# A change to a kernel

A Trainium2 kernel in raw Bass. Each change is traced through the code before it is run; then its result is given, and at the end why.

## The inputs

From the reference program:

~~~python
D_MODEL = 2048
BATCH = 1
SEQ = 256
DEPTH = 1
HEAD_DIM = 64
N_Q_HEADS = 16
N_KV_HEADS = 4
ATTN_WIDTH = N_Q_HEADS * HEAD_DIM
KV_WIDTH = N_KV_HEADS * HEAD_DIM
WINDOW = 128
BLOCK = 128
RWKV_HEAD = 64
N_RWKV_HEADS = 16
RWKV_WIDTH = N_RWKV_HEADS * RWKV_HEAD
DECAY_LORA = 64
AAA_LORA = 64
MV_LORA = 32
GATE_LORA = 160
RWKV_GN_EPS = 64e-5
ATTN_COLS = ATTN_WIDTH + 2 * KV_WIDTH
SHIFT_WIDTH = 3 * RWKV_WIDTH + DECAY_LORA + AAA_LORA + GATE_LORA
IN_WIDTH = ATTN_COLS + SHIFT_WIDTH + 2 * D_MODEL
N_GROUPS = 4
EXPERTS_PER_GROUP = 8
N_EXPERTS = N_GROUPS * EXPERTS_PER_GROUP
TOP_K = 2
EXPERT_HIDDEN = D_MODEL // 4
MOE_BLOCK = 128
NORM_EPS = 1e-5
kernel_name = "hybrid_swa_rwkv7_hmoe"
~~~

The reference program's inputs, by name, type and shape:

~~~text
x: float32 [1, 256, 2048]
attn_norm_w: float32 [1, 2048]
w_in: float32 [1, 2048, 8992]
shift_mix: float32 [1, 3360]
attn_sinks: float32 [1, 16]
rwkv_w0: float32 [1, 1024]
rwkv_w_up: float32 [1, 64, 1024]
rwkv_a0: float32 [1, 1024]
rwkv_a_up: float32 [1, 64, 1024]
rwkv_g_up: float32 [1, 160, 1024]
rwkv_k_k: float32 [1, 1024]
rwkv_k_a: float32 [1, 1024]
rwkv_r_k: float32 [1, 16, 64]
rwkv_ln_w: float32 [1, 1024]
rwkv_ln_b: float32 [1, 1024]
vres_down: float32 [0, 2048, 32]
vres_mix: float32 [0, 32]
vres_up: float32 [0, 32, 1024]
vres_v0: float32 [0, 1024]
w_branch_a: float32 [1, 1024, 2048]
w_branch_b: float32 [1, 1024, 2048]
w_out: float32 [1, 2048, 2048]
ffn_norm_w: float32 [1, 2048]
router_group_w: float32 [1, 2048, 4]
router_group_b: float32 [1, 4]
router_expert_w: float32 [1, 2048, 32]
router_expert_b: float32 [1, 32]
expert_w_gate: float32 [1, 32, 2048, 512]
expert_w_up: float32 [1, 32, 2048, 512]
expert_w_down: float32 [1, 32, 512, 2048]
final_norm_w: float32 [2048]
~~~

## The kernel

This version passes the check below. Parts that the changes do not touch are left out, as marked.

~~~python
import concourse.bass as bass
from concourse import mybir
from contextlib import ExitStack
F32 = mybir.dt.float32
F32R = mybir.dt.float32r
I32 = mybir.dt.int32
ALU = mybir.AluOpType
ACT = mybir.ActivationFunctionType
AX = mybir.AxisListType
P = 128
TOK = 256
TT = TOK // P
D = 2048
KT = D // P
# ... lines 15 to 18 left out
HALVES = 2
# ... lines 20 to 30 left out
LORA_W = 2 * LORA + GLORA
GA0 = LORA0 + LORA_W
# ... lines 33 to 37 left out
SLOT = 4096
RING = 4
# ... lines 40 to 43 left out
_at = 0
for _name, _n in VEC_ROWS:
# ... lines 46 to 51 left out
_at = 0
for _name, _n in CONST_COLS:
# ... lines 54 to 56 left out
def constants():
# ... lines 58 to 73 left out
    lv = [(t < x) & (t // (2 * b) == x // (2 * b)) & (t // b != x // b) for b in (1, 2, 4, 8, 16, 32)]
# ... lines 75 to 101 left out
def hybrid_layer(nc, a, out):
    with ExitStack() as ctx:
# ... lines 104 to 106 left out
        def S(name):
            if name not in sems:
                sems[name] = ctx.enter_context(nc.semaphore(name))
            return sems[name]
        ring = sb("ring", [P, RING, SLOT])
# ... lines 112 to 130 left out
        ps = ctx.enter_context(nc.psum_tensor("ps", [P, 8, 512], F32))
        def over(stack, name, shape, dt=F32R):
            return stack.enter_context(nc.sbuf_tensor(name, shape, dt))
        with ExitStack() as early:
            over(early, "below_w", [P, 15104], F32)
            w3 = [over(early, f"w_{x}", [P, 3, 1024]) for x in ("hi", "lo")]
            w1 = [over(early, f"w4_{x}", [P, 1, 1024]) for x in ("hi", "lo")]
# ... lines 138 to 143 stand in the diff
            n_hi, n_lo = (over(late, f"n_{x}", [P, KT, TOK]) for x in ("hi", "lo"))
            over(late, "below_v", [P, 25344 - 20480], F32)
            v3 = [over(late, f"v_{x}", [P, 3, 1024]) for x in ("hi", "lo")]
        arena = sb("arena", [P, 17152 + 15360])
        def C(name, n=None, at=0):
            w = dict(CONST_COLS)[name]
# ... lines 150 to 154 left out
        def A(at, n):
            return arena[:, at:at + n]
# ... lines 157 to 160 left out
        HT, ZB, LZ0, LW0, AT0, T0 = 0, 4096, 10240, 11008, 15104, 17152
        hT = A(HT, 4096).rearrange("p (k t) -> p k t", k=KT)
        zT = A(ZB, 6144).rearrange("p (c t) -> p c t", c=24)
        lz = A(LZ0, 768).rearrange("p (c t) -> p c t", c=3)
        wua, g1w, g2w, w0row = (A(LW0 + 1024 * i, 1024) for i in range(4))
# ... lines 166 to 173 stand in the diff
        probsT = U(2, 2).rearrange("p (b h q) -> p b h q", b=2, h=8)
        qT = U(4, 2).rearrange("p (c t) -> p c t", c=8)
        kTa = A(T0 + 6144, 512).rearrange("p (c t) -> p c t", c=2)
        vA = A(T0 + 6656, 512).rearrange("p (a c) -> p a c", a=TT)
        gates = [[A(8192 + 1024 * (2 * b + g), 1024).rearrange("p (a n) -> p a n", a=TT) for g in range(2)] for b in range(2)]
# ... lines 179 to 185 stand in the diff
        YS = A(27392, 512)
        GC, UC = A(27904, 512), A(28416, 512)
        OH = A(28928, 256)
        OHW = A(29184, 256)
        CTB = A(29440, 256)
        SGT = A(29696, 128)
        HIDT = A(29824, 128)
# ... lines 193 to 200 left out
        def cols(c0, half, w):
            return w_in[:, c0:c0 + w].rearrange("(k p) n -> p k n", p=P)[:, 8 * half:8 * half + 8, :]
        def slot(n, w=512):
            return ring[:, n % RING, 0:8 * w].rearrange("p (k n) -> p k n", k=8)
        def pieces(b):
            return [(w1[x][:, 0, :] if b == 3 else w3[x][:, b, :]) for x in range(2)]
        def hf(x, k, t0=0, n=TOK):
            return (h_hi, h_lo)[x][:, k, t0:t0 + n]
# ... lines 209 to 212 left out
        PRODUCTS = ((0, 0), (0, 1), (1, 0))
        UZ, UQ, UL, UM, UO = 48, 24, 6, 32, 32
        GD = 3
        UG = 8 * GD
        UX = UQ + UL + UG
# ... lines 218 to 239 left out
        def v_piece(x):
            c = x // 4
            s = c % RING if x < UM else c % 2
            return s, ring[:, s, 1024 * (x % 4):1024 * (x % 4) + 1024]
        def q_buffer(x):
            return x % 3, 4 + UZ + x - 2 if x >= 3 else 4 + UZ - 4 + x + 1
        NZ = 0
# ... lines 247 to 258 stand in the diff
                return A(12288 if p else 0, EW)
            return ring[:, 2:4, :].rearrange("p s n -> p (s n)") if p == 1 else ring[:, 0:2, :].rearrange("p s n -> p (s n)")
        def second_up(i):
            return FW if i == 0 else place(4)[:, 2048 * (i - 1):2048 * i]
        assert NM % RING == 0 and NO % RING == 0
# ... lines 264 to 274 left out
        def _(sp):
            def load(n, dst, src, turn=0, per=0):
                if per or n >= RING:
                    sp.wait_ge(S("chunk_used"), turn * per + (n - RING + 1))
                sp.dma_start(dst, src).then_inc(S(f"slot_full{n % RING}"), 16)
            xv = a["x"][0].rearrange("(a p) d -> p a d", p=P)
            sp.dma_start(cst[:, 0:256], a["consts"][:, 0:256]).then_inc(S("ident_in"), 16)
            for t in range(TT):
                sp.dma_start(x_raw[:, t, :], xv[:, t, :]).then_inc(S(f"x_in{t}"), 16)
            zc = w_in.rearrange("(k p) n -> p k n", p=P)
            for c in range(4):
                load(NZ + c, slot(NZ + c), cols(Z0 + 512 * (c // 2), c % 2, 512))
            with sp.Fori(1, 3) as i:
                for c in range(4):
                    b, h = divmod(c, 2)
                    load(NZ + c, slot(NZ + c), zc[:, 8 * h:8 * h + 8, bass.ds(i * RW + (Z0 + 512 * b), 512)], turn=i, per=4)
            for c in range(6):
# ... lines 292 to 303 stand in the diff
                        sp.dma_start(rw[:, :, o:o + n], a[key][0].rearrange("(k p) n -> p k n", p=P)).then_inc(S("rw_in"), 16)
            wo = a["w_out"][0].rearrange("(k p) n -> p k n", p=P)
            eg = a["expert_w_gate"][0].rearrange("e (p k) h -> p e (k h)", p=P)
            eu = a["expert_w_up"][0].rearrange("e (p k) h -> p e (k h)", p=P)
            ed = a["expert_w_down"][0].rearrange("e (p k) n -> p e (k n)", p=P)
            for c in range(8):
                sp.wait_ge(S("chunk_used"), NM + 5 + c if c < 2 else NO + c - 1)
                sp.dma_start(ring[:, c % 2, :].rearrange("p (k n) -> p k n", k=8),
                             wo[:, 8 * (c % 2):8 * (c % 2) + 8, 512 * (c // 2):512 * (c // 2) + 512])\
                    .then_inc(S(f"slot_full{c % 2}"), 16)
                if 2 <= c < 6:
                    if c == 2:
                        sp.wait_ge(S("v_used"), UM)
                    if c == 4:
                        sp.wait_ge(S("chunk_used"), NO)
                    w = eg if c < 4 else eu
                    sp.dma_start(place(c // 2 - 1)[:, SLOT * (c % 2):SLOT * (c % 2) + SLOT], w[:, 0, SLOT * (c % 2):SLOT * (c % 2) + SLOT])\
                        .then_inc(S(f"place{c // 2 - 1}"), 16)
            def uload(i, expert, last_group=False):
                w = (eg, eu, ed)[i % 3][:, bass.ds(expert, 1), :].rearrange("p e n -> p (e n)")
                if last_group and i >= UPG - 3:
                    for ev, o, n in zip((("place1", "slot_full2"), ("slot_full0", "slot_full1", "up_last"),
                                         ("place3", "down_third", "down_last"))[i - UPG + 3],
                                        (0, SLOT, SLOT + 2048), (SLOT, 2048 if i >= UPG - 2 else SLOT, 2048)):
                        sp.dma_start(place(i)[:, o:o + n], w[:, o:o + n]).then_inc(S(ev), 16)
                else:
                    sp.dma_start(place(i), w).then_inc(S(f"place{i % 4}"), 16)
            for h in range(2):
                sp.wait_ge(S("chunk_used"), NE - 1 + h)
                sp.dma_start(place(2)[:, SLOT * h:SLOT * h + SLOT], ed[:, 0, SLOT * h:SLOT * h + SLOT]).then_inc(S("place2"), 16)
            sp.wait_ge(S("v_used"), UM + UO)
            uload(3, 1)
            sp.wait_ge(S("lg_ps"), 1)
            sp.dma_start(second_up(0), eu[:, 1, 0:2048]).then_inc(S("place0"), 16)
            for r in range(1, 4):
                sp.wait_ge(S("g0_rows"), r)
                sp.dma_start(second_up(r), eu[:, 1, 2048 * r:2048 * r + 2048]).then_inc(S("place0"), 16)
            for i in range(5, UPG):
                sp.wait_ge(S("unit_used"), i - 3)
                uload(i, i // 3)
            with sp.Fori(1, GROUPS - 1) as g:
                experts = [sp.snap(g * GE + j) for j in range(GE)]
                for i in range(UPG):
                    sp.wait_ge(S("unit_used"), g * UPG + (i - 3))
                    uload(i, experts[i // 3])
            for i in range(UPG):
                sp.wait_ge(S("unit_used"), (GROUPS - 1) * UPG + (i - 3))
                uload(i, NEXP - GE + i // 3, True)
            def store_out(turn):
                for n in range(2 * TT):
                    t, h = divmod(n, 2)
                    sp.wait_ge(S("fin"), 2 * TT * turn + n + 1)
# ... lines 356 to 358 left out
            over = sp.value_load(flag[0:1, 0:1], min_val=0, max_val=1)
            store_out(0)
            sp.wait_ge(S("stored"), 32 * TT)
            with sp.If(over > 0):
                sp.wait_ge(S("unit_used"), UPG * GROUPS)
                with sp.Fori(0, NEXP) as e:
                    sp.wait_ge(S("fb_dn_ps"), e * 2 + 1)
                    for s in range(4):
                        w = (eg if s < 2 else eu)[:, bass.ds(e, 1), SLOT * (s % 2):SLOT * (s % 2) + SLOT]
                        sp.dma_start(ring[:, s, :], w.rearrange("p e n -> p (e n)")).then_inc(S("fb_up_in"), 16)
                    sp.wait_ge(S("fb_up_used"), e + 1)
# ... lines 370 to 374 left out
                sp.wait_ge(S("stored"), 64 * TT)
        @block.gpsimd
        def _(pool):
# ... lines 378 to 380 left out
            for dst, src in ((sink[:, :], a["attn_sinks"][0].partition_broadcast(P)), (wua[0:64, :], a["rwkv_w_up"][0]),
                             (wua[64:128, :], a["rwkv_a_up"][0]), (g1w[:, :], a["rwkv_g_up"][0, 0:128, :]),
                             (g2w[0:32, :], a["rwkv_g_up"][0, 128:160, :]), (w0row[0:1, :], a["rwkv_w0"]),
                             (rbias[:, 0:4], a["router_group_b"][0].partition_broadcast(P)),
# ... lines 385 to 391 stand in the diff
                        pool.wait_ge(S("v1_ps"), 10 * hh + 2 * (lv - 1))
# ... lines 393 to 398 stand in the diff
            for nb in range(4):
                if nb == 2:
                    pool.dma_start(x_sb[:, :, :], a["x"][0].rearrange("(a p) d -> p a d", p=P)).then_inc(S("x2_in"), 16)
# ... lines 402 to 409 left out
        def _(pe):
            mm = nc.tensor.matmul
            def full(n, turn=0, per=0):
                pe.wait_ge(S(f"slot_full{n % RING}"), turn * (16 * per // RING) + 16 * (n // RING + 1))
# ... lines 414 to 442 left out
            def unit(buf, out, ks, start, stop):
                hi, lo = pieces(buf)
# ... lines 445 to 460 left out
            for x in range(UQ):
# ... lines 462 to 479 left out
                last.then_inc(S("w_used"), 1)
            pe.wait_ge(S("qk_done"), 8)
            for y in range(UL):
                h, t = divmod(y, 3)
                m = (128, 128, 32)[t]
                pe.wait_ge(S("w_lo"), UZ + UQ + y + 1)
                hi, lo = pieces(q_buffer(UQ + y)[0])
# ... lines 487 to 490 left out
                last.then_inc(S("w_used"), 1)
            for y in range(UG):
# ... lines 493 to 495 left out
                pe.wait_ge(S("w_lo"), UZ + UQ + UL + y + 1)
                hi, lo = pieces(q_buffer(UQ + UL + y)[0])
                for t in range(TT):
                    for i in range(2):
                        for p, (w, v) in enumerate(PRODUCTS):
# ... lines 501 to 523 stand in the diff
            pe.wait_ge(S("qk_done"), 10)
            pe.wait_ge(S("va_done"), 2)
            pe.wait_ge(S("gate_out"), 4)
            for u in range(4):
                n, hg = divmod(u, 2)
                if u:
                    pe.wait_ge(S("pv_done"), u)
                for j in range(4):
                    for hp in range(2):
                        r = slice(64 * hp, 64 * hp + 64)
# ... lines 534 to 540 stand in the diff
                for kb in range(n + 1):
# ... lines 542 to 548 stand in the diff
                    kv = 2 * hg + hp
                    o = ps[64 * (j % 2):64 * (j % 2) + 64, 0, 128 * (2 * hp + j // 2):128 * (2 * hp + j // 2) + 128]
# ... lines 551 to 557 stand in the diff
            pairs = [(cp, hp, ci, j) for ci in range(2) for j in range(4) for hp in range(2) for cp in range(2)]
# ... lines 559 to 564 left out
            for hh in range(HALVES):
# ... lines 566 to 575 left out
                for j in range(HJ):
                    t = j // 2
                    if j % 2 == 0:
                        wl = mm(ps[:, t, :], lz[0:64, 0, 128 * t:128 * t + 128], wua[0:64, hc:hc + 512], start=True, stop=False)
                    else:
                        wl = mm(ps[:, t, :], C("ones")[0:1, :], w0row[0:1, hc:hc + 512], start=False, stop=True)
                    al = mm(ps[:, 2 + j // 2, 256 * (j % 2):256 * (j % 2) + 256],
# ... lines 583 to 589 stand in the diff
                        for cp in range(2):
# ... lines 591 to 597 left out
                pe.wait_ge(S("a_done"), hh + 1)
# ... lines 599 to 617 stand in the diff
                for cp, hp, ci, j in pairs:
# ... lines 619 to 624 left out
                for cp, hp, ci, j in pairs:
                    r, q, c = slice(64 * hp, 64 * hp + 64), slice(64 * cp, 64 * cp + 64), 2 * ci + cp
# ... lines 627 to 633 stand in the diff
                    r, q, c = slice(64 * hp, 64 * hp + 64), slice(64 * cp, 64 * cp + 64), 2 * ci + cp
# ... lines 635 to 637 left out
                for cp, hp, ci, j in pairs:
                    r = slice(64 * hp, 64 * hp + 64)
# ... lines 640 to 646 stand in the diff
                        last = tp(ps[:, ci, 128 * j:128 * j + 128], BT[:, j, 128 * ci:128 * ci + 128])
# ... lines 648 to 659 left out
                for lv in range(1, 6):
                    pe.wait_ge(S("ltm_done"), 5 * hh + lv)
                    pe.wait_ge(S("x_done"), 10 * hh + 2 * lv)
                    for cp, hp, ci, j in pairs:
                        q = slice(64 * cp, 64 * cp + 64)
                        last = mm(ps[across(cp, hp), hp, 256 * ci + 64 * j:256 * ci + 64 * j + 64], blk(U(6), hp, ci, j)[q],
# ... lines 666 to 672 stand in the diff
                    pe.wait_ge(S("v1_done"), 10 * hh + 2 * lv)
                    pe.wait_ge(S("xt_done"), 12 * hh + 2 * lv)
                    if lv < 5:
# ... lines 676 to 681 left out
                    for hp in range(2):
                        for cp, ci, j in quads:
                            w = across(cp, hp)
# ... lines 685 to 700 stand in the diff
                def nA(hp, ci, j):
# ... lines 702 to 706 left out
                for cp, hp, ci, j in pairs:
# ... lines 708 to 720 stand in the diff
                    y = ps[across(cp, hp), hp, o]
# ... lines 722 to 729 left out
                for c in (1, 2):
                    ci, cp = divmod(c, 2)
                    if c > 1:
                        pe.wait_ge(S("s_done"), 2 * hh + c - 1)
                    for j in range(HJ):
                        for hp in range(2):
                            r = slice(64 * hp, 64 * hp + 64)
                            o = 512 * cp + 256 * ci + 64 * j
# ... lines 738 to 744 stand in the diff
                    for j in range(HJ):
                        for hp in range(2):
                            r = slice(64 * hp, 64 * hp + 64)
# ... lines 748 to 754 stand in the diff
                    mm(o, g1w[:, hc + 128 * j:hc + 128 * j + 128], lz[:, 1, :], start=True, stop=False)
# ... lines 756 to 758 left out
                for j in range(HJ):
                    for ci in range(2):
# ... lines 761 to 769 stand in the diff
                        for p, (w, x) in enumerate(PRODUCTS):
# ... lines 771 to 857 left out
            def experts(g, first, last_group):
# ... lines 859 to 876 left out
                for j in range(GE):
# ... lines 878 to 888 left out
                    if new:
                        gate_rows(0, 3).then_inc(S("g0_rows"), 1)
                        pe.wait_ge(S("g0_rows"), 4)
                        pe.sem_inc(S("unit_used"), 1)
                    else:
                        landed(3 * j)
                        pe.wait_ge(S("gc_done"), g * 4 + j)
# ... lines 896 to 902 stand in the diff
                        first_scatter()
                    def up_wave(i):
                        if last_expert and i != 1:
                            ev, count = (("slot_full0", SLOT_LOADS), None, ("slot_full1", SLOT_LOADS), ("up_last", 0))[i]
                            pe.wait_ge(S(ev), count + 16)
# ... lines 908 to 971 left out
            over = pe.value_load(flag[0:1, 0:1], min_val=0, max_val=1)
# ... lines 973 to 1005 left out
        def _(act):
# ... lines 1007 to 1076 left out
            def lora_out(t):
                m = (128, 128, 32)[t]
                act.wait_ge(S("z_done"), 4 + 24)
                act.wait_ge(S("w_used"), 4 + UZ + UQ + 3 + t + 1)
                f(zs[0:m, t, :], ps[0:m, 4 + t, TOK:2 * TOK], ACT.Copy).then_inc(S("z_rest"), 1)
                act.wait_ge(S("zs_done"), 5 + 24 + t + 1)
                f(lz[0:m, t, :], zs[0:m, t, :], ACT.Copy, scale=omm[0:m, t:t + 1]).then_inc(S("za_done"), 1)
            gate_tile = [0]
            def gate_out():
                q = gate_tile[0]
                gate_tile[0] += 1
                b, t = divmod(q, 2)
# ... lines 1089 to 1095 stand in the diff
                    .then_inc(S("gate_out"), 1)
                act.wait_ge(S("gate_out"), q + 1)
                act.dma_start(gate_d[:, t, 512 * b:512 * b + 512], gtmp[:, t, :]).then_inc(S(f"gate_stored{t}"), 16)
            for x in range(UX + LAG):
                if x < UX:
                    n, src, shape = q_piece(x)
                    if x % 4 == 0 and x < UQ or x in (UQ, UQ + 3) or x >= UQ + UL and (x - UQ - UL) % 4 == 0:
                        act.wait_ge(S(f"slot_full{n % RING}"), 16 * (n // RING + 1))
                    buf, used = q_buffer(x)
                    act.wait_ge(S("w_used"), used)
                    f(shape(pieces(buf)[0]), src, ACT.Copy).then_inc(S("w_hi"), 1)
# ... lines 1107 to 1111 left out
                elif e == UQ - 1:
                    act.wait_ge(S("w_used"), 4 + UZ + UQ)
                    for t in range(TT):
                        f(vA[:, t, :], ps[:, 2 + t, 0:KV_W], ACT.Copy, scale=rstd[:, 4 + t:5 + t]).then_inc(S("va_done"), 1)
                elif UQ + 3 <= e < UQ + UL:
                    lora_out(e - UQ - 3)
                elif e >= UQ + UL and (e - UQ - UL) % 8 == 7:
# ... lines 1119 to 1121 left out
                    gate_out()
# ... lines 1123 to 1126 left out
            def v_hi(y):
# ... lines 1128 to 1154 stand in the diff
                act.wait_ge(S("half_ps"), half_at("a", hh))
                for j in range(HJ):
                    last = f(U(5)[:, 256 * j:256 * j + 256], ps[:, 2 + j // 2, 256 * (j % 2):256 * (j % 2) + 256],
                             ACT.Sigmoid, bias=vec("a0", HJ * hh + j))
# ... lines 1159 to 1166 stand in the diff
                    for dst, w, sgn in ((8, 0, 1.0), (9, 0, -1.0), (10, 1, 1.0)):
# ... lines 1168 to 1173 stand in the diff
                def blocks(ap, w):
# ... lines 1175 to 1186 stand in the diff
                f(U(4, 2).rearrange("p (g x) -> p g x", g=16)[:, :, 0:64],
                  ps[:, 2:4, :].rearrange("p b (g x) -> p (b g) x", g=8), ACT.Copy).then_inc(S("mv_done"), 1)
                for lv in range(1, 6):
                    for hp in range(2):
                        act.wait_ge(S("v1_ps"), 10 * hh + 2 * (lv - 1) + hp + 1)
                        if lv > 1:
                            act.wait_ge(S("wt_ps"), 10 * hh + 2 * (lv - 2) + hp + 1)
# ... lines 1194 to 1214 stand in the diff
                    f(m_hi[:, 0:4, :], yT[:, 0:4, :], ACT.Copy).then_inc(S("m_hi_done"), 1)
                    v_hi(1)
                    v_hi(2)
            act.wait_ge(S("y_done"), HALVES)
            assert gate_tile[0] == 16
            f(m_hi[:, 4:8, :], yT[:, 4:8, :], ACT.Copy).then_inc(S("m_hi_done"), 1)
            def n_hi_out(nb):
                for t in range(TT):
                    o, i = n_block(nb, t)
                    act.wait_ge(S("mtr_ps"), TT * nb + t + 1)
                    f(n_hi[o], i, ACT.Copy).then_inc(S("n_hi_done"), 1)
# ... lines 1226 to 1258 left out
            over = act.value_load(flag[0:1, 0:1], min_val=0, max_val=1)
# ... lines 1260 to 1307 left out
        def _(dve):
# ... lines 1309 to 1332 left out
            dve.sem_inc(S("w_used"), 4)
# ... lines 1334 to 1379 left out
            def z_lo(x, i):
                n, src = z_piece(x)
                hi, lo = (o.rearrange("p (k n) -> p k n", k=8) for o in pieces(x % 4))
                dve.wait_ge(S("w_hi"), i * 16 + (x + 1))
                v.tensor_tensor(lo, src, hi.bitcast(F32), ALU.subtract).then_inc(S("w_lo"), 1)
                if x % 4 == 3:
                    dve.wait_ge(S("w_lo"), i * 16 + (x + 1))
                    dve.sem_inc(S("chunk_used"), 1)
# ... lines 1388 to 1430 left out
            for x in range(UX + LAG):
                if x < UX:
                    n, src, shape = q_piece(x)
                    hi, lo = (shape(o) for o in pieces(q_buffer(x)[0]))
                    dve.wait_ge(S("w_hi"), UZ + x + 1)
                    v.tensor_tensor(lo, src, hi.bitcast(F32), ALU.subtract).then_inc(S("w_lo"), 1)
                    if x % 4 == 3 and x < UQ or x in (UQ + 2, UQ + 5) or x >= UQ + UL and (x - UQ - UL) % 4 == 3:
                        dve.wait_ge(S("w_lo"), UZ + x + 1)
                        dve.sem_inc(S("chunk_used"), 1)
# ... lines 1440 to 1451 left out
            for u in range(4):
                n, hg = divmod(u, 2)
                w = 128 * (n + 1)
                sc = ps[:, 0:4, :].rearrange("p b (j k) -> p (b j) k", j=2)
# ... lines 1456 to 1474 left out
            def v_lo(y):
                hi, lo = late_pieces(y % 3)
# ... lines 1477 to 1480 left out
                    dve.sem_inc(S("chunk_used"), 1)
# ... lines 1482 to 1484 left out
            for hh in range(HALVES):
# ... lines 1486 to 1533 left out
                mt = ps[:, 0:4, :].rearrange("p b (g w x) -> p (b g) w x", g=4, w=2)
# ... lines 1535 to 1588 left out
                v.tensor_tensor(g16(U(5)), g16(Y), rep(gn[:, 0, :], 64), ALU.subtract).then_inc(S("yc_done"), 1)
# ... lines 1590 to 1752 left out
            over = dve.value_load(flag[0:1, 0:1], min_val=0, max_val=1)
# ... lines 1754 to 1848 left out
def kernel(**inputs):
# ... lines 1850 to 1858 left out
    for key, arr in arrays.items():
        aps[key[3:]] = nc.dram_tensor(key, arr.shape, _mybir.dt.from_np(arr.dtype), kind="ExternalInput").ap()
# ... lines 1861 to 1864 left out
~~~

## The check

Each version is built for the chip and then run in the instruction-level simulator with its race detector on. The run must end, and the outputs must be finite and agree with the reference within bounds. A version can fail by a data race, a semaphore race, a deadlock, NaN or inf, wrong values, a read of memory that it has not written, or a refusal by the build. The simulator fills memory that was never written with NaN and refuses most reads of bytes that still belong to an earlier tile. The race detector takes semaphore waits and drains, with what follows from them, as order. Queue order serves between TensorE's matmuls and transposes, except in the row-tile case below; on another engine it does not order a compute instruction's write after an earlier compute instruction's read, whatever the distance. It also counts as data races, when nothing orders them, two engines on one PSUM bank and 32-partition quadrant, reads included; two matmuls from different row tiles of one tiling mode into one bank and quadrant; and two Pool instructions in which different Q7 cores both read or both write the same 16 partitions, the cores being counted from each operand's start partition. A wait on an engine's compute instruction covers its earlier compute instructions. Most reads of SBUF or PSUM bytes last written under another tensor's name are refused, padding included.

## Change 1, to the kernel above

~~~diff
--- before.py
+++ after.py
@@ -138,6 +138,8 @@
             over(early, "below_h", [P, 1024], F32)
             h2 = over(early, "h_both", [P, KT, 2, TOK])
             h_hi, h_lo = (h2[:, :, x, :] for x in range(2))
+        with ExitStack() as mid:
+            f4 = [over(mid, f"f_{x}", [P, 4, 512]) for x in ("hi", "lo")]
         with ExitStack() as late:
             m_hi, m_lo = (over(late, f"m_{x}", [P, KT, TOK]) for x in ("hi", "lo"))
             over(late, "below_n", [P, 4096], F32)
@@ -166,8 +168,10 @@
         attnT = A(AT0, 2048).rearrange("p (c t) -> p c t", c=8)
         yT = zT[:, 16:24, :]
         def U(i, n=1):
+            if i >= 7:
+                return ring[:, 2:4, :].rearrange("p s n -> p (s n)")[:, 1024 * (i - 7):1024 * (i - 7 + n)]
             return A(T0 + 1024 * i, 1024 * n)
-        x_sb = U(4, 4).rearrange("p (a d) -> p a d", a=TT)
+        x_sb = A(T0 + 4096, 4096).rearrange("p (a d) -> p a d", a=TT)
         x_raw = A(ZB, 4096).rearrange("p (a d) -> p a d", a=TT)
         junk = U(0, 4).rearrange("p (a d) -> p a d", a=TT)
         probs = U(0, 2).rearrange("p (h k) -> p h k", h=8)
@@ -179,7 +183,7 @@
         hfn = A(8192, 4096).rearrange("p (a d) -> p a d", a=TT)
         fout = A(0, 4096).rearrange("p (a d) -> p a d", a=TT)
         hfT = A(8192, 4096).rearrange("p (k t) -> p k t", k=KT)
-        rw = U(14)[:, 0:576].rearrange("p (k n) -> p k n", k=KT)
+        rw = A(T0 + 14336, 576).rearrange("p (k n) -> p k n", k=KT)
         junk3 = A(20480, 512)
         sspart = rs[:, 1100:1108]
         XS = A(25344, 2048).rearrange("p (k s) -> p k s", k=KT)
@@ -247,12 +251,45 @@
         NQ = NZ + 12
         NL = NQ + 6
         NG = NL + 2
+        NF = NG + 2 * GD
         NM = NG + 16
         NO = NM + 8
         NE = NO + 8
+        UF = (8 - GD) * KT
+        F0 = UZ + UX
         UPG = 3 * GE
         EW = 2 * SLOT
-        SLOT_LOADS = 16 * (NO // RING + 4)
+        def slot_of(n):
+            return n % RING if n < NF else (n - NF) % 2 if n < NM else (n - NM) % RING
+        def landed_by(n):
+            return 16 * sum(slot_of(i) == slot_of(n) for i in range(n + 1))
+        SLOT_LOADS = landed_by(NM + 4) + 64
+        SLOT2_LOADS = landed_by(NM + 6)
+        FILL_U = ((13, 2, 1), (13, 2, 1), (22, 3, 1), (22, 3, 1))
+        FILL_H = (dict(wl=1, ks=1, vtr=3, bon=12, l=3, mt=1, v1=(1, 1, 1, 1, 1), ua=2, s=1, yy=6, end=7),
+                  dict(wl=1, ks=1, vtr=3, bon=10, l=3, mt=1, v1=(1, 1, 1, 1, 1), ua=2, s=1, yy=5, end=0))
+        FILLS, _n = {}, 0
+        for _u, _row in enumerate(FILL_U):
+            for _at, _c in zip(("sc", "pt", "pv"), _row):
+                FILLS[_u, _at] = (_n, _n + _c)
+                _n += _c
+        for _hh, _row in enumerate(FILL_H):
+            for _at in ("wl", "ks", "vtr", "bon", "l", "mt"):
+                FILLS[f"h{_hh}", _at] = (_n, _n + _row[_at])
+                _n += _row[_at]
+            for _lv in range(1, 6):
+                FILLS[f"h{_hh}", f"v{_lv}"] = (_n, _n + _row["v1"][_lv - 1])
+                _n += _row["v1"][_lv - 1]
+            for _at, _c in (("ua", _row["ua"]), ("s1", _row["s"]), ("s2", _row["s"]), ("yy", _row["yy"]), ("end", _row["end"])):
+                FILLS[f"h{_hh}", _at] = (_n, _n + _c)
+                _n += _c
+        assert _n == 2 * UF, _n
+        def f_src(y):
+            return ring[:, slot_of(NF + y // 8), 512 * (y % 8):512 * (y % 8) + 512]
+        def f_pieces(y):
+            return [f4[x][:, y % 4, :] for x in range(2)]
+        def pieces_after(key):
+            return min(UF, FILLS[key][1] // 2 + 4)
         def place(n):
             p = n % 4
             if p % 2 == (p > 1):
@@ -292,12 +329,21 @@
                 load(NQ + c, slot(NQ + c), cols(512 * (c // 2), c % 2, 512))
             for h in range(2):
                 load(NL + h, slot(NL + h, LORA_W), cols(LORA0, h, LORA_W))
-            for c in range(16):
+            for c in range(2 * GD):
                 load(NG + c, slot(NG + c), cols(GA0 + 512 * (c // 2), c % 2, 512))
+            for c in range(2 * GD, 16):
+                n = NG + c
+                sp.wait_ge(S("chunk_used"), NF - 1 + (c - 2 * GD) if c < 2 * GD + 2 else n - 1)
+                sp.dma_start(ring[:, slot_of(n), :].rearrange("p (k n) -> p k n", k=8), cols(GA0 + 512 * (c // 2), c % 2, 512))\
+                    .then_inc(S(f"slot_full{slot_of(n)}"), 16)
             wa = a["w_branch_a"][0].rearrange("(k p) n -> p k n", p=P)
             wb = a["w_branch_b"][0].rearrange("(k p) n -> p k n", p=P)
             for c in range(8):
-                load(NM + c, slot(NM + c), (wa, wb)[c % 2][:, :, 512 * (c // 2):512 * (c // 2) + 512])
+                if c == 2:
+                    sp.wait_ge(S("yc_done"), HALVES)
+                sp.wait_ge(S("chunk_used"), NM - 1 + c if c < 2 else NM if c < 4 else NM + c - 3)
+                sp.dma_start(ring[:, c % RING, :].rearrange("p (k n) -> p k n", k=8),
+                             (wa, wb)[c % 2][:, :, 512 * (c // 2):512 * (c // 2) + 512]).then_inc(S(f"slot_full{c % RING}"), 16)
                 if c == 4:
                     sp.wait_ge(S("y_done"), HALVES)
                     for o, n, key in ((0, 4, "router_group_w"), (4, 32, "router_expert_w")):
@@ -385,7 +431,18 @@
                              (rbias[:, 4:36], a["router_expert_b"][0].partition_broadcast(P))):
                 pool.dma_start(dst, src).then_inc(S("small_in"), 16)
             pool.wait_ge(S("const_in"), 16)
+            f_at = [0]
+            def f_lo(upto):
+                for y in range(f_at[0], max(upto, f_at[0])):
+                    hi, lo = f_pieces(y)
+                    pool.wait_ge(S("w_hi"), F0 + y + 1)
+                    pool.tensor_tensor(lo, f_src(y), hi.bitcast(F32), ALU.subtract).then_inc(S("w_lo"), 1)
+                    if y % 8 == 7:
+                        pool.wait_ge(S("w_lo"), F0 + y + 1)
+                        pool.sem_inc(S("chunk_used"), 1)
+                f_at[0] = max(upto, f_at[0])
             for hh in range(HALVES):
+                f_lo(pieces_after((f"h{hh}", "bon")))
                 pool.wait_ge(S("lt_done"), hh + 1)
                 for lv in range(1, 6):
                     if lv > 1:
@@ -393,6 +450,7 @@
                     pool.tensor_tensor(U(6).rearrange("p (g x) -> p g x", g=16),
                                        U(8).rearrange("p (g x) -> p g x", g=16),
                                        tile16(C("lvlT", 64, 64 * lv)), ALU.mult).then_inc(S("ltm_done"), 1)
+                    f_lo(pieces_after((f"h{hh}", "mt" if lv == 1 else f"v{lv - 1}")))
             pool.wait_ge(S("m_lo_done"), 3)
             for t in range(TT):
                 pool.wait_ge(S(f"gate_stored{t}"), 16 * 8)
@@ -501,23 +559,21 @@
                             last = mm(ps[:, GD_BANK[b] + t, :], hf(v, 2 * n + i, 128 * t, 128), (hi, lo)[w][:, 512 * i:512 * i + 512],
                                       start=n == 0 and i == 0 and p == 0, stop=n == 7 and i == 1 and p == 2)
                 last.then_inc(S("w_used"), 1)
-            gate_part = [2 * GD * KT]
-            def gate_mm(count):
-                for m in range(gate_part[0], gate_part[0] + count):
-                    tile, k = divmod(m, KT)
-                    b, t = divmod(tile, TT)
-                    n = NG + 2 * b + k // 8
-                    if k == 0 and tile >= 2 * GD + 2:
-                        pe.wait_ge(S("gate_out"), tile - 1)
-                    if k % 8 == 0:
-                        full(n)
-                    last = mm(ps[:, 6 + tile % 2, :], hT[:, k, 128 * t:128 * t + 128], slot(n)[:, k % 8, :],
-                              start=k == 0, stop=k == KT - 1)
-                    if t and k % 8 == 7:
-                        last.then_inc(S("chunk_used"), 1)
+            def gate_mm(key):
+                for m in range(*FILLS[key]):
+                    y, t = divmod(m, TT)
+                    b, k = divmod(y, KT)
+                    if t == 0:
+                        pe.wait_ge(S("w_lo"), F0 + y + 1)
+                    if k == 0 and b:
+                        pe.wait_ge(S("gate_out"), 2 * (GD + b - 1) + t + 1)
+                    for p, (w, v) in enumerate(PRODUCTS):
+                        last = mm(ps[:, 6 + t, :], hf(v, k, 128 * t, 128), f_pieces(y)[w],
+                                  start=k == 0 and p == 0, stop=k == KT - 1 and p == 2)
+                    if t:
+                        last.then_inc(S("w_used"), 1)
                     elif k == KT - 1:
                         last.then_inc(S("gate_ps"), 1)
-                gate_part[0] += count
             sc = ps[:, 0:4, :].rearrange("p b (j k) -> p (b j) k", j=2)
             pt = [ps[:, 4:6, :].rearrange("p b (h q) -> p (b h) q", h=4),
                   ps[:, 2:4, :].rearrange("p b (h q) -> p (b h) q", h=4)]
@@ -534,7 +590,7 @@
                         last = mm(sc[:, 4 * hp + j, 0:128 * (n + 1)], qT[r, 4 * hg + j, 128 * n:128 * n + 128],
                                   kTa[r, hg, 0:128 * (n + 1)], start=True, stop=True)
                 last.then_inc(S("sc_ps"), 1)
-                gate_mm((10, 10, 17, 17)[u])
+                gate_mm((u, "sc"))
                 if u == 0:
                     pe.wait_ge(S("gate_out"), 2 * GD)
                 pe.wait_ge(S("pr_done"), u + 1)
@@ -542,7 +598,7 @@
                     for h in range(8):
                         last = tp(pt[kb][:, h, :], probs[:, h, 128 * kb:128 * kb + 128])
                 last.then_inc(S("pt_ps"), 1)
-                gate_mm((2, 2, 3, 3)[u])
+                gate_mm((u, "pt"))
                 pe.wait_ge(S("pt_done"), (1, 2, 4, 6)[u])
                 for h in range(8):
                     hp, j = divmod(h, 4)
@@ -551,7 +607,7 @@
                     for kb in range(n + 1):
                         last = mm(o, vA[:, kb, 64 * kv:64 * kv + 64], probsT[:, kb, h, :], start=kb == 0, stop=kb == n)
                 last.then_inc(S("pv_ps"), 1)
-                gate_mm(1)
+                gate_mm((u, "pv"))
             def blk(ap, hp, ci, j, w=64):
                 o = w * (8 * hp + 4 * ci + j)
                 return ap[:, o:o + w]
@@ -583,7 +639,7 @@
                             wua[64:128, hc + 128 * j:hc + 128 * j + 128], lz[64:128, 0, :], start=True, stop=True)
                 wl.then_inc(S("half_ps"), 1)
                 al.then_inc(S("half_ps"), 1)
-                gate_mm(1)
+                gate_mm((f"h{hh}", "wl"))
                 pe.wait_ge(S("sg_done"), hh + 1)
                 for j in range(HJ):
                     for t in range(TT):
@@ -599,19 +655,19 @@
                 for b in range(2):
                     last = mm(ps[:, 2 + b, :], C("blk"), U(7)[:, 512 * b:512 * b + 512], start=True, stop=True)
                 last.then_inc(S("half_ps"), 1)
-                gate_mm(1)
+                gate_mm((f"h{hh}", "ks"))
                 pe.wait_ge(S("nrm_done"), hh + 1)
                 for ci in range(2):
                     for j in range(HJ):
                         last = tp(ps[:, 2 + ci, 128 * j:128 * j + 128], yT[:, HJ * hh + j, 128 * ci:128 * ci + 128])
                 last.then_inc(S("half_ps"), 1)
-                gate_mm(3)
+                gate_mm((f"h{hh}", "vtr"))
                 pe.wait_ge(S("rk_done"), hh + 1)
                 pe.wait_ge(S("P_done"), hh + 1)
                 for b in range(2):
                     last = mm(ps[:, 4 + b, :], C("blk"), U(12)[:, 512 * b:512 * b + 512], start=True, stop=True)
                 last.then_inc(S("half_ps"), 1)
-                gate_mm(11)
+                gate_mm((f"h{hh}", "bon"))
                 def tk(ap, c):
                     return ap[:, 64 * c:64 * c + 64]
                 pe.wait_ge(S("arbk"), hh + 1)
@@ -627,7 +683,7 @@
                     last = mm(ps[q, 2 + 2 * hp + ci, 128 * j:128 * j + 128], tk(BT[r, j, :], c),
                               AR[r, j, :, 64 * c:64 * c + 64], start=True, stop=True)
                 last.then_inc(S("half_ps"), 1)
-                gate_mm(3)
+                gate_mm((f"h{hh}", "l"))
                 pe.wait_ge(S("x0_done"), hh + 1)
                 pe.wait_ge(S("lt_done"), hh + 1)
                 for cp, hp, ci, j in pairs:
@@ -640,7 +696,7 @@
                     last = mm(ps[across(cp, hp), 4 + hp, 256 * ci + 64 * j:256 * ci + 64 * j + 64],
                               tk(AR[r, j, 0, :], 2 * ci + cp), C("ident")[r, 64 * hp:64 * hp + 64], start=True, stop=True)
                 last.then_inc(S("half_ps"), 1)
-                gate_mm(2)
+                gate_mm((f"h{hh}", "mt"))
                 pe.wait_ge(S("mt_done"), hh + 1)
                 for ci in range(2):
                     for j in range(HJ):
@@ -666,7 +722,7 @@
                                   blk(U(12), hp, ci, j)[q], start=True, stop=True)
                         if (cp, ci, j) == (1, 1, HJ - 1):
                             last.then_inc(S("v1_ps"), 1)
-                    gate_mm(2 if lv == 1 else 1)
+                    gate_mm((f"h{hh}", f"v{lv}"))
                     if lv == 1:
                         pe.wait_ge(S("mv_done"), hh + 1)
                         pe.wait_ge(S("kt_done"), hh + 1)
@@ -685,16 +741,13 @@
                             last = mm(ps[w, 4 + hp, 256 * ci + 64 * j:256 * ci + 64 * j + 64], blk(U(14), hp, ci, j)[w],
                                       blk(U(13), hp, ci, j)[w], start=True, stop=True)
                         last.then_inc(S("wt_ps"), 1)
-                    if 1 < lv < 4:
-                        gate_mm(1)
-                gate_mm(1)
                 pe.wait_ge(S("xt_done"), 12 * hh + 12)
                 for cp, hp, ci, j in pairs:
                     q, w = slice(64 * cp, 64 * cp + 64), across(cp, hp)
                     last = mm(ps[q, 2 + 2 * hp + ci, 128 * j:128 * j + 128], blk(U(13), hp, ci, j)[w],
                               blk(MVA, hp, ci, j, 128)[w], start=True, stop=True)
                 last.then_inc(S("half_ps"), 1)
-                gate_mm(2)
+                gate_mm((f"h{hh}", "ua"))
                 pe.wait_ge(S("ua_done"), hh + 1)
                 def nU(hp, ci, j):
                     return blk(UA, hp, ci, j, 128)[:, 0:64]
@@ -708,13 +761,11 @@
                     q, r, o = slice(64 * cp, 64 * cp + 64), slice(64 * hp, 64 * hp + 64), slice(256 * ci + 64 * j, 256 * ci + 64 * j + 64)
                     last = mm(ps[r, 2 + cp, o], nA(hp, ci, j)[q], blk(U(2), hp, ci, j)[q], start=True, stop=True)
                 last.then_inc(S("half_ps"), 1)
-                gate_mm(1)
                 for cp, hp, ci, j in pairs:
                     q, r, o = slice(64 * cp, 64 * cp + 64), slice(64 * hp, 64 * hp + 64), slice(256 * ci + 64 * j, 256 * ci + 64 * j + 64)
                     mm(ps[r, 4 + cp, o], blk(U(3), hp, ci, j)[q], blk(U(7), hp, ci, j)[q], start=True, stop=False)
                     last = mm(ps[r, 4 + cp, o], blk(U(2), hp, ci, j)[q], nU(hp, ci, j)[q], start=False, stop=True)
                 last.then_inc(S("half_ps"), 1)
-                gate_mm(1)
                 pe.wait_ge(S("rb_done"), hh + 1)
                 for cp, hp, ci, j in pairs:
                     q, o = slice(64 * cp, 64 * cp + 64), slice(256 * ci + 64 * j, 256 * ci + 64 * j + 64)
@@ -738,7 +789,7 @@
                             last = mm(ps[r, 4, 256 * (c - 1) + 64 * j:256 * (c - 1) + 64 * j + 64], U(10)[r, o:o + 64], state(c, hp, j),
                                       start=True, stop=True)
                     last.then_inc(S("s_ps"), 1)
-                    gate_mm(1)
+                    gate_mm((f"h{hh}", f"s{c}"))
                 pe.wait_ge(S("s_done"), 2 * hh + 2)
                 for c in (1, 2, 3):
                     ci, cp = divmod(c, 2)
@@ -748,7 +799,7 @@
                             last = mm(ps[across(cp, hp), 2 + hp, 256 * ci + 64 * j:256 * ci + 64 * j + 64],
                                       tk(AR[r, j, 1, :], c), state(c, hp, j), start=True, stop=True)
                 last.then_inc(S("half_ps"), 1)
-                gate_mm(6)
+                gate_mm((f"h{hh}", "yy"))
                 pe.wait_ge(S("y0_done"), hh + 1)
                 for j in range(HJ):
                     o = ps[:, 4 + j // 2, 256 * (j % 2):256 * (j % 2) + 256]
@@ -761,9 +812,7 @@
                         last = tp(ps[:, j // 2, 256 * (j % 2) + 128 * ci:256 * (j % 2) + 128 * ci + 128],
                                   U(4)[:, 512 * ci + 128 * j:512 * ci + 128 * j + 128])
                 last.then_inc(S("half_ps"), 1)
-                if hh == 0:
-                    gate_mm(8)
-            assert gate_part[0] == 16 * KT
+                gate_mm((f"h{hh}", "end"))
             def late_unit(left, buf, bank, ks, start, stop):
                 for t in range(TT):
                     for n, k in enumerate(ks):
@@ -896,7 +945,7 @@
                         for i in range(4):
                             if last_expert and i == 2:
                                 first_scatter()
-                                pe.wait_ge(S("slot_full2"), SLOT_LOADS - 48)
+                                pe.wait_ge(S("slot_full2"), SLOT2_LOADS + 16)
                             last = gate_rows(j, i)
                         last.then_inc(S("unit_used"), 1)
                     if not (new or last_expert):
@@ -1089,7 +1138,7 @@
                 if b < GD:
                     act.wait_ge(S("w_used"), 4 + UZ + UQ + UL + 8 * b + 8)
                 else:
-                    act.wait_ge(*((S("chunk_used"), NG + 2 * b + 2) if t else (S("gate_ps"), b + 1 - GD)))
+                    act.wait_ge(*((S("w_used"), 4 + F0 + KT * (b - GD + 1)) if t else (S("gate_ps"), b - GD + 1)))
                 if q >= 2:
                     act.wait_ge(S(f"gate_stored{t}"), 16 * b)
                 f(gtmp[:, t, :], ps[:, GD_BANK[b] + t if b < GD else 6 + t, :], ACT.Sigmoid, scale=rstd[:, 4 + t:5 + t])\
@@ -1128,27 +1177,45 @@
                 s, src = v_piece(y)
                 if y % 4 == 0:
                     c = y // 4
-                    act.wait_ge(S(f"slot_full{s}"), 16 * (NM // RING + (c // RING + 1 if y < UM else 3 + (c - 8) // 2)))
+                    act.wait_ge(S(f"slot_full{s}"), landed_by(NM + c) if y < UM else landed_by(NM + 4 + s) + 16 * ((c - 8) // 2 + 1))
                 if y >= 3:
                     act.wait_ge(S("v_used"), y - 2)
                 f(late_pieces(y % 3)[0], src, ACT.Copy).then_inc(S("v_hi"), 1)
+            f_at = [0]
+            def f_hi(upto):
+                for y in range(f_at[0], max(upto, f_at[0])):
+                    if y % 8 == 0:
+                        act.wait_ge(S(f"slot_full{slot_of(NF + y // 8)}"), landed_by(NF + y // 8))
+                    if y >= 4:
+                        act.wait_ge(S("w_used"), 4 + F0 + y - 3)
+                    f(f_pieces(y)[0], f_src(y), ACT.Copy).then_inc(S("w_hi"), 1)
+                f_at[0] = max(upto, f_at[0])
+            act.wait_ge(S("h_lo_done"), 8)
+            f_hi(4)
             for u in range(4):
                 n, hg = divmod(u, 2)
                 w = 128 * (n + 1)
-                if u:
+                if u == 2:
                     gate_out()
+                    gate_out()
+                if u == 3:
+                    f_hi(2 * KT + 4)
+                    gate_out()
+                    gate_out()
+                f_hi(pieces_after((u, "sc")) - (3, 3, 5, 5)[u])
                 act.wait_ge(S("sm_done"), u + 1)
                 f(probs[:, :, 0:w], probs[:, :, 0:w], ACT.Exp).then_inc(S("ex_done"), 1)
                 f(aes[:, :], aes[:, :], ACT.Exp).then_inc(S("ex_done"), 1)
-                if u == 3:
-                    gate_out()
+                f_hi(pieces_after((u, "sc")))
                 act.wait_ge(S("pt_ps"), u + 1)
                 for kb in range(n + 1):
                     f(probsT[:, kb, :, :], ps[:, 4 - 2 * kb:6 - 2 * kb, :].rearrange("p b (h q) -> p (b h) q", h=4),
                       ACT.Copy).then_inc(S("pt_done"), 1)
+                f_hi(pieces_after((u, "pt")))
                 act.wait_ge(S("pv_ps"), u + 1)
                 f(attnT[:, 4 * hg:4 * hg + 4, 128 * n:128 * n + 128], ps[:, 0, :].rearrange("p (c q) -> p c q", c=4),
                   ACT.Copy).then_inc(S("pv_done"), 1)
+                f_hi(pieces_after((u, "pv")))
             for hh in range(HALVES):
                 act.wait_ge(S("half_ps"), half_at("wl", hh))
                 f(U(4).rearrange("p (b n) -> p b n", b=2), ps[:, 0:2, :], ACT.Sigmoid).then_inc(S("sg_done"), 1)
@@ -1159,8 +1226,13 @@
                 last.then_inc(S("a_done"), 1)
                 act.wait_ge(S("kkr_done"), hh + 1)
                 f(U(7), U(6), ACT.Square).then_inc(S("sq_done"), 1)
+                f_hi(pieces_after((f"h{hh}", "wl")))
+                if hh == 1:
+                    gate_out()
+                    gate_out()
                 act.wait_ge(S("half_ps"), half_at("ks", hh))
                 f(U(11).rearrange("p (b n) -> p b n", b=2), ps[:, 2:4, :], ACT.Sqrt).then_inc(S("nrm_done"), 1)
+                f_hi(pieces_after((f"h{hh}", "ks")))
                 act.wait_ge(S("half_ps"), half_at("cum", hh))
                 for cp in range(2):
                     cum = ps[:, 4 - 4 * cp:6 - 4 * cp, :].rearrange("p b (g w n) -> p (b g) w n", g=4, w=2)
@@ -1168,6 +1240,7 @@
                         last = f(U(dst).rearrange("p (g c n) -> p g c n", g=8, c=2)[:, :, cp, :], cum[:, :, w, :], ACT.Exp,
                                  scale=sgn * DECAY_C)
                 last.then_inc(S("P_done"), 1)
+                f_hi(pieces_after((f"h{hh}", "vtr")))
                 def byhead(dst, banks, ev):
                     f(dst, ps[:, banks:banks + 2, :].rearrange("p b (j h x) -> p (b j) h x", j=4, h=2), ACT.Copy)\
                         .then_inc(S(ev), 1)
@@ -1175,12 +1248,18 @@
                     return ap.rearrange("p (h g x) -> p g h x", h=2, g=8, x=w)
                 act.wait_ge(S("half_ps"), half_at("vtr", hh))
                 byhead(blocks(U(7), 64), 2, "vt2_done")
-                gate_out()
+                if hh == 0:
+                    f_hi(3 * KT + 4)
+                    gate_out()
+                    gate_out()
+                f_hi(pieces_after((f"h{hh}", "bon")))
+                f_hi(pieces_after((f"h{hh}", "l")))
                 act.wait_ge(S("half_ps"), half_at("at", hh))
                 f(U(4, 2).rearrange("p (g x) -> p g x", g=16)[:, :, 64:128],
                   ps[:, 4:6, :].rearrange("p b (g x) -> p (b g) x", g=8), ACT.Copy).then_inc(S("at_done"), 1)
                 act.wait_ge(S("half_ps"), half_at("bt", hh))
                 byhead(blocks(U(2), 64), 0, "bt_done")
+                f_hi(pieces_after((f"h{hh}", "mt")))
                 act.wait_ge(S("half_ps"), half_at("kt", hh))
                 byhead(blocks(U(3), 64), 4, "kt_done")
                 act.wait_ge(S("half_ps"), half_at("mv", hh))
@@ -1194,21 +1273,22 @@
                         else:
                             act.wait_ge(S("xt_done"), 12 * hh + 2)
                         f(U(14)[:, 512 * hp:512 * hp + 512], ps[:, hp, :], ACT.Copy).then_inc(S("v1_done"), 1)
-                    if lv == 4 - hh:
-                        gate_out()
+                    f_hi(pieces_after((f"h{hh}", f"v{lv}")))
                 act.wait_ge(S("half_ps"), half_at("ua", hh))
                 f(U(12, 2).rearrange("p (b n) -> p b n", b=4), ps[:, 2:6, :], ACT.Copy, scale=-1.0)\
                     .then_inc(S("ua_done"), 1)
+                f_hi(pieces_after((f"h{hh}", "ua")))
                 act.wait_ge(S("half_ps"), half_at("y0", hh))
                 f(U(8).rearrange("p (b n) -> p b n", b=2), ps[:, 0:2, :], ACT.Copy).then_inc(S("y0_done"), 1)
+                f_hi(pieces_after((f"h{hh}", "s2")) + 1)
                 act.wait_ge(S("yc_done"), hh + 1)
                 f(U(4), U(5), ACT.Square).then_inc(S("ysq_done"), 1)
                 act.wait_ge(S("var_done"), hh + 1)
                 f(gn[:, 1, :], gn[:, 1, :], ACT.Sqrt).then_inc(S("gsd_done"), 1)
-                if hh == 0:
+                f_hi(pieces_after((f"h{hh}", "end")))
+                if hh == 1:
+                    act.wait_ge(S("w_used"), 4 + F0 + UF)
                     gate_out()
-                else:
-                    act.wait_ge(S("chunk_used"), NG + 16)
                     f(m_hi[:, 8:16, :], attnT, ACT.Copy).then_inc(S("m_hi_done"), 1)
                     v_hi(0)
                     gate_out()
~~~

### Trace

1. Hunks in order.
 - New stack `mid` with `f4` (hi, lo, [P,4,512]).
 - `U(i>=7)` moves to ring slots 2 and 3; `x_sb` and `rw` keep arena addresses.
 - Constants NF, UF, F0, `slot_of`, `landed_by`, FILLS, `f_src`, `f_pieces`, `pieces_after`.
 - SP: gate chunks 6..15 go to slots 0/1; branch weights get new waits.
 - Pool: `f_lo` computes lo pieces.
 - PE: `gate_mm` becomes three-product, waits `w_lo`, incs `w_used`; fill counts by key.
 - PE: the `slot_full2` wait after `first_scatter` becomes SLOT2_LOADS+16.
 - ACT: `gate_out` waits, `f_hi`, reordered `gate_out`.

2. Fill counts. GD=3, KT=16, so UF=80 and 2*UF=160. FILL_U rows: 16+16+26+26=84. Row h0: 1+1+3+12+3+1=21, five v1 give 26, ua 2 gives 28, s1 and s2 give 30, yy 6 gives 36, end 7 gives 43. Row h1: 1+1+3+10+3+1=19, 24, 26, 28, 33, 33. Total 84+43+33=160, so the assert holds. The class-like variables `_at`, `_n`, `_c` sit in function scope and are local.

3. Ring numbering. NZ=0, NQ=12, NL=18, NG=20, NF=26, NM=36, NO=44, NE=52. `slot_of(26..35)` alternates 0,1. The first new load, n=26, waits `chunk_used`>=25; slot 0 was last held by chunk 24, whose release is count 25. n=27 waits 26, covering chunk 25 in slot 1. n=28 waits 27, releasing chunk 26; this is n-1. Slots 2 and 3 hold chunks 22 and 23, released at 24. These closings match one by one.

4. Does `landed_by` equal the real completion count? Slot 0: chunks 0,4,...,24 are 7 loads, then 26,28,30,32,34 are 5, so landed_by(26)=128. Slot 1: 1,...,25 are 7, then 5. Chunks NM..NM+3 have slots 0..3: slot 0 becomes 13, slot 2 has 2,...,22 = 6 and then 7. NM+4..7 give 14,14,8,8. For y>=UM, `landed_by(NM+4+s)`+16 per later load matches eight wo loads split over slots 0/1. SLOT_LOADS=16*14+64=288, slot 2's SLOT2_LOADS=128; the last-group load on `slot_full2` adds 16, wait 144. In the old code SLOT_LOADS-48 for slot 2 was 16*(11+4)-48=192: 11 for chunks below 44, plus one. The new one agrees with its 8 plus one.

5. Branch loads: c=0 waits 35, c=1 waits 36. Slot 0's last user is chunk 34, released at 35; slot 1's is 35, released at 36. c=2,3 wait `yc_done`>=2 and chunk_used>=36. c=4 waits NM+1=37 (slot 0, chunk 36), c=5 38, c=6 39, c=7 40. Is the ring region U(7..14) free at `yc_done`=2? U(8) holds y0, read by the left-out DVE lines before `yc_done`, which fires on the centring of Y. U(7..14) read by PE in hh=1 ends with state matmuls, before that. The bonus terms and GN tail after `yc_done` use U(4), U(5); g is in PSUM. Any later use of a U(>=7) lies in left-out lines, unprinted.

6. Are U(7..14) in ring 2/3 first written after chunks 22/23 are read? U(7) spans slots 2,3: eight kilowords, exactly U7..U14. ACT writes U(7) in hh=0 by Square, after h0 events; chunk 23 is DVE/ACT read in the gate pass. The ACT reads are earlier and PE depends on DVE's lo pieces, `w_used`, before `sc`. Slices such as `U(12,2)` give 1024*5..7, inside 8192. U(14) gives the last 1024. `U(8)` is also Pool's operand, unchanged in kind.

7. Does Fori or any other reader use the old arena U(7..14)? `x_sb` is arena T0+4096..8192 and `kTa` at T0+6144, `vA` at T0+6656 are arena. The reason for moving is that h_hi/h_lo must remain live: the tail of `h2` overlaps the arena's or a following region. The sizes: below_w 15104, w3 6144, w1 2048, below_h 1024, h2 8192: 24320 start, end 32512 = 17152+15360. So h2 spans offsets 24320..32512, where old U(7)=T0+7168=24320 begins. U(0..6) ends exactly at 24320. This is clean.

8. f4: first tensor of `mid`, at offset 0, size 2*2048=4096. The early stack is closed, so it starts at the same base as the arena: HT=0..4096, which is hT. Is hT dead? The former gate_mm read hT; the new one reads h_hi/h_lo. The lora/gates do not read hT; the gates print `hf`. `h_lo_done` >=8 is awaited by ACT before f_hi(4), covering the DVE subtraction that reads hT. `late` m_hi (4096) starts at 0 also: m_hi[:,0:4] occupies offsets 0..1024, written by ACT at hh=0's old branch.

9. That branch needs care. The `m_hi[:, 0:4, :]` write is under the old `if hh == 0` / `else` structure. m_hi is [P,16,256], 4096 long at offset 0; f_hi tile occupies 0..2048 and f_lo 2048..4096. The new code is `if hh == 1`: wait w_used>=4+F0+80, gate_out, then m_hi[:,8:16] from attnT, v_hi(0), gate_out, then m_hi[:,0:4]. All f piece reads by PE are ended by the w_used wait. The f_lo writes by Pool precede PE's use. So f4 is dead there.

10. `w_used` count: UX=24+6+24=54, F0=102. The z phase gives 48, the q phase 54, DVE's initial 4. PE incs per y with t==1, so after y the count is 4+F0+y+1. f_hi(y) waits 4+F0+y-3, that is piece y-4 done. Pool's f_lo has no own wait on w_used but waits w_hi>=F0+y+1, which follows ACT's wait on the same piece; transitive order holds. `k==KT-1` with t==0 incs gate_ps; t==1 incs w_used 16 per block. gate_out waits gate_ps>=b-2, or w_used>=4+F0+16(b-2). Correct.

11. PSUM reuse: for k==0 and b>0, t waits gate_out>=2(GD+b-1)+t+1. For b=1, t=0 needs 7, t=1 needs 8. Block 0's first write to banks 6/7 has no gate_out wait. Which banks do the first three blocks use? GD_BANK is left out; old code's tile>=2*GD+2 guard also left the first unguarded, and the PE waits gate_out>=4 before u=0. GD_BANK[2] would be the one finished last, and u=0 awaits gate_out 6 before pt in banks 4,5, so the third occupies 4/5 plausibly.

12. Deadlock check of f_lo on Pool. f_lo is first called at hh=0 with pieces_after(h0,bon). Who makes lo for the attention fills (u=0, `sc` fill 0..13, y=0..6)? The Pool loop runs f_lo up to that bound before waiting lt_done, so it follows ACT freely. h0 bon ends at 84+1+1+3+12=101, giving 54. ACT's f_hi reaches these values in its program: before `at` it calls bon=54 and l (104→56). Pool then waits lt_done, which needs left-out DVE lines and PE's matmuls up to `lt`. PE's l fill uses up to m=103, y=51<54; mt ends 105, y=52 is ready. v1 ends 106, y=52; Pool after level 1 makes mt piece bound 56.

13. Later levels: v1..v5 end at 106..110 →57,57,57,58,59 bounds. PE's ua fill ends 112, y=55; after lv=5 Pool has v4 (109→58). s1,s2: 113,114; yy 120, y=59; end 127, y=63. Pool's h1 first call bound: h1 bon ends 127+5+10=142→75, so it covers y=58 onward once Pool leaves hh=0, with no wait between. Closed.

14. h1: PE mt ends 146, y=72; v5 151; ua 153; s 155; yy 160, y=79. Pool bounds: mt 77, v1..v4: 147→77, 148→78, 149→78, 150→79. After lv=5 in hh=1, f_lo is called with pieces_after at `mt if lv==1 else v{lv-1}`, so lv=5 gives v4: end 150, bound 75+4=79. PE yy needs y=79, meaning w_lo>=F0+80. Recount: ends before h1 are 84+43=127; wl 128, ks 129, vtr 132, bon 142, l 145, mt 146, v1 147, v2 148, v3 149, v4 150. 150//2+4=79. The loop makes y=0..78.

15. Does anything make y=79? After the loops Pool goes to `m_lo_done`>=3; no further f_lo is printed, and the hunk is contiguous through `pool.wait_ge(S("m_lo_done"), 3)`. Recheck the earlier h1 bon bound: 142//2+4=75. The max over calls is 79 exclusive. FILLS yy in h1 covers 155..160, so m=158 is y=79, t=0, waiting w_lo>=102+80. w_lo otherwise comes from DVE in z and q passes, 48+54=102. With Pool's 79, w_lo ends at 181 against 182.

16. Recheck the v1 row: h1 v1 is (1,1,1,1,1), and its `bon` count is 10. Sum back from 160: yy starts 155, s2 154, s1 153, ua 151..153, v5 150..151, v4 149..150. So v4's end is 150 and the bound 79 stands. The call order: lv=1 uses mt, lv=2 v1, lv=5 v4. Confirmed.

17. Consequence: the h1 `yy` fill blocks PE before `half_ps` of g, so y_done never reaches 2; chunk 35's release (y=79, y%8==7) is also missing, so SP's chunk_used>=36 and ACT's w_used>=4+F0+80 never pass. Pool waits m_lo_done>=3, which depends on later products. Left-out DVE lines could add the last lo only if changed; the diff shows no such line.

18. Forecast: ring counts, overlaps and PSUM orders close, but one low piece is never produced on any schedule, so the run is expected to stop with PE waiting on `w_lo`.

Verdict before the run: it deadlocks (chance of passing: 6 in 100).

### Result

The version deadlocked.

~~~text
DeadlockException: Deadlock detected!
simulate(): machine quiescent with 47 timeline(s) still parked — deadlock:
  core 0 I-151: parked on SemWait { wait: SyncWait { sync_type: semaphore, id: 107, ant_name: Some("chunk_used"), wait_mode: sem_ge_imm, wait_value: Some(36), wait_reg: None }, receive_overhead_ns: 0 }
  core 0 I-4511: parked on SemWait { wait: SyncWait { sync_type: semaphore, id: 133, ant_name: Some("w_lo"), wait_mode: sem_ge_imm, wait_value: Some(182), wait_reg: None }, receive_overhead_ns: 29 }
  core 0 I-603: parked on SemWait { wait: SyncWait { sync_type: semaphore, id: 137, ant_name: Some("m_lo_done"), wait_mode: sem_ge_imm, wait_value: Some(3), wait_reg: None }, receive_overhead_ns: 8 }
[cut]
~~~

## Trying a fix

Step 15 found it: PE's `w_lo` 182 is y=79, which Pool skips before its `m_lo_done` 3 wait; SP's `chunk_used` 36 needs the same piece. `f_lo(UF)` after the loops supplies both. The opposite slip, ACT's `s2` bound `80 + 1`, is capped too.

~~~diff
--- before.py
+++ after.py
@@ -452,4 +452,5 @@
                                        tile16(C("lvlT", 64, 64 * lv)), ALU.mult).then_inc(S("ltm_done"), 1)
                     f_lo(pieces_after((f"h{hh}", "mt" if lv == 1 else f"v{lv - 1}")))
+            f_lo(UF)
             pool.wait_ge(S("m_lo_done"), 3)
             for t in range(TT):
@@ -1281,5 +1282,5 @@
                 act.wait_ge(S("half_ps"), half_at("y0", hh))
                 f(U(8).rearrange("p (b n) -> p b n", b=2), ps[:, 0:2, :], ACT.Copy).then_inc(S("y0_done"), 1)
-                f_hi(pieces_after((f"h{hh}", "s2")) + 1)
+                f_hi(min(UF, pieces_after((f"h{hh}", "s2")) + 1))
                 act.wait_ge(S("yc_done"), hh + 1)
                 f(U(4), U(5), ACT.Square).then_inc(S("ysq_done"), 1)
~~~

ACT makes high piece 79 after `ua`, so Pool can bring `w_lo` to 182 and then `chunk_used` to 36, without waiting on anything behind PE's `yy` fill. The cap removes a copy of piece 80 from branch weights. No space is added. What remains is whatever the stop hid: reuse of ring slots 2 and 3 after `yc_done`, the late tensors over `f4`, and the expert load counts. Chance of passing: 77 in 100.

The patched version failed with a semaphore race.

~~~text
SemaphoreRace: DVE (I-9200) increments semaphore 107:chunk_used from 36 to 37 and is not ordered after SP (I-151)'s wait for it >= 36, which can be met by Pool (I-604) (incremented it to 36) and also by this update: on hardware the wait may pass after either.
~~~

### A second try, on top of the first

The run shows the first fault gone: Pool now raises `chunk_used` to 36, and a race it hid appears. The message sets SP's wait for 36, which is branch chunk c=1, against DVE's step to 37, likely `v_lo(3)`. DVE follows ACT's `v_hi`. The change made ACT wait `w_used` 4 + 102 + 80 = 186 there instead of `chunk_used` NG + 16 = 36. That count follows Pool's `w_lo` 182 through PE, but `pool.sem_inc` comes after 182, so nothing puts it before DVE's increment. A repair must order the 37th increment after Pool's 36th. ACT's old wait, restored before `v_hi(0)`, does so for every later `v_lo` release. `w_used` stays, since `m_hi` overlies `f4`.

~~~diff
--- before.py
+++ after.py
@@ -1290,4 +1290,5 @@
                 if hh == 1:
                     act.wait_ge(S("w_used"), 4 + F0 + UF)
+                    act.wait_ge(S("chunk_used"), NM)
                     gate_out()
                     f(m_hi[:, 8:16, :], attnT, ACT.Copy).then_inc(S("m_hi_done"), 1)
~~~

NM is 36, and Pool reaches it after `w_lo` 182 without needing ACT's later work, so the new wait closes no cycle. DVE's 37th increment comes after `v_hi`, hence after this wait and Pool's increment, which also settles SP's waits for 36. No count or space changes. The remaining risk is later: ring slots 2 and 3 after `yc_done`, and `SLOT_LOADS`. Chance of passing: 80 in 100.

The patched version passed the check.

The pass confirms both additions together: Pool makes y = 79, and ACT waits until Pool has raised `chunk_used` to 36 before `v_hi(0)`. They cure both faults; the patched version was not run on a chip. No run tested the cap `min(UF, ...)` alone, so it is not proven needed. Try 2's "likely `v_lo(3)`" and its order of DVE after `v_hi` rest on left-out lines. Its "must order the 37th increment after Pool's 36th" is too strict: an order of DVE's increment after SP's wait would serve as well. If DVE's increment does follow `v_hi`, it also follows PE's use of y = 79 and so Pool's read of the ring slot. The second run therefore shows a race on the count, not a slot overwritten too early. All the filler work stays; ACT gives up only starting its late part before that release.

## Why change 1 failed

Two rules decide the case. From the code and the first message: a wait needs enough increments to be issued at all, and none of them behind the wait itself. Before the change there were no filler low pieces: PE read `hT` and raised `chunk_used` itself.

The second run adds this. For a wait for at least a count, an increment that it did not count is safe when ordered after the wait, or after the increments that the wait counted. DVE's was ordered after neither. Before the change `act.wait_ge(S("chunk_used"), NG + 16)` stood ahead of `v_hi(0)` and gave the order. A wait on `w_lo` covers Pool's subtraction, not the later `pool.sem_inc`.

A chip would hang on the missing piece as well: the count is missing on every schedule, and the Trainium skill's page on debugging hangs names unsatisfiable semaphore waits as a cause.
On a chip.

The trace in hindsight. The verdict was right, by the real cause of the deadlock. Steps 14 to 16 decided it.

Step 8 is false: m_hi[:, 0:4] "written by ACT at hh=0's old branch"; it stands in the `else`, hh = 1. Step 13 is false: v1..v5 "→57,57,57,58,59"; v3 ends at 108, giving 58, so 57, 57, 58, 58, 59.

Step 9 took the `w_used` wait as enough for the tiles, and nobody asked what the removed `chunk_used` wait had ordered. Step 18's "ring counts, overlaps and PSUM orders close" says nothing of order between Pool's and DVE's releases, where the second run found a race. The trace also missed ACT's bound of 81 after `s2`.

Steps 5, 6, 8 and 11 rest partly on left-out lines, step 11 on "plausibly"; the patched version's pass reports no fault there. The first run settles step 17's doubt: no left-out line supplies the piece.

To carry over. When a producer's work is spread over calls with computed bounds, evaluate the bound of its last call before its next blocking wait and compare it with the consumer's last index. An assert on the consumer's total does not cover the producer. When a wait is replaced, list what the old one ordered, above all where two engines increment one semaphore.
